# A change to a kernel

A Trainium2 kernel in Tile. Each change is traced through the code before it is run; then its result is given, and at the end why.

## The inputs

From the reference program:

~~~python
D_MODEL = 2048
BATCH = 1
SEQ = 512
DEPTH = 1
HEAD_DIM = 128
D_MIX = D_MODEL
A_HEADS = (D_MIX // 2) // HEAD_DIM
A_KV_HEADS = 2
A_WINDOW = 128
A_BLOCK = 128
B_HEADS = (D_MIX // 2) // HEAD_DIM
DILATED_PATTERNS = ((128, 1), (512, 4), (2048, 16))
B_BLOCK = 64
ROT_DIM = HEAD_DIM // 4
ROPE_THETA = 500000.0
D_FF = 4 * D_MODEL
PLE_DIM = 256
ALPHA = (2.0 * DEPTH) ** 0.25
BETA = (8.0 * DEPTH) ** -0.25
LN_EPS = 1e-5
RMS_EPS = 1e-6
NEG_INF = -1e30
A_Q = A_HEADS * HEAD_DIM
A_KV = A_KV_HEADS * HEAD_DIM
B_QKV = B_HEADS * HEAD_DIM
D_IN = A_Q + 2 * A_KV + 3 * B_QKV
kernel_name = "hybrid_window_gqa_dilated_attn_deepnorm"
_first_inputs = setup_inputs
_narrow_inputs = setup_inputs
~~~

The reference program's inputs, by name, type and shape:

~~~text
x: float32 [1, 512, 2048]
p: float32 [1, 1, 512, 256]
positions: int32 [1, 512]
w_in: float32 [1, 2048, 4608]
sink_a: float32 [1, 8]
gn_a: float32 [1, 1024]
gn_b: float32 [1, 1024]
w_o: float32 [1, 2048, 2048]
ln1_g: float32 [1, 2048]
ln1_b: float32 [1, 2048]
w1: float32 [1, 2048, 8192]
w2: float32 [1, 8192, 2048]
w_ple: float32 [1, 256, 2048]
w_ple_gate: float32 [1, 2048, 2048]
ln2_g: float32 [1, 2048]
ln2_b: float32 [1, 2048]
~~~

## The kernel

This version passes the check below. Parts that the changes do not touch are left out, as marked.

~~~python
import math
from contextlib import ExitStack
import numpy as np
import concourse.bass as bass
import concourse.tile as tile
from concourse import mybir
from concourse.masks import make_identity
from concourse._compat import with_exitstack
F32 = mybir.dt.float32
R32 = mybir.dt.float32r
I32 = mybir.dt.int32
AF = mybir.ActivationFunctionType
ALU = mybir.AluOpType
P = 128
S = 512
D = 2048
NT = D // P
HD = 128
NQ = S // P
FF = 8192
FC = 1024
NFC = FF // FC
PLE = 256
ALPHA = 2.0 ** 0.25
LN_EPS = 1e-5
RMS_EPS = 1e-6
NEG = -1e30
SCALE = HD ** -0.5
THETA = 500000.0
PAT = ((128, 1), (512, 4), (2048, 16))
WIN = 128
@with_exitstack
def block_kernel(ctx: ExitStack, tc: tile.TileContext, xT, pT, positions, w_in, w_o, w_gate, w_ple,
                 w1, w2, vecs, lnb, sink, mask_a, mask_b, rot, out):
    nc = tc.nc
    const = ctx.enter_context(tc.tile_pool(name="const", bufs=1))
    st = ctx.enter_context(tc.tile_pool(name="st", bufs=4))
    dr = ctx.enter_context(tc.tile_pool(name="dr", bufs=1, space=bass.MemoryType.DRAM))
    tpc = tc.tile_pool(name="tp", bufs=1)
    tp = tpc.__enter__()
    p1 = tc.tile_pool(name="p1", bufs=1)
# ... lines 42 to 44 left out
    psc = tc.tile_pool(name="ps", bufs=4, space=bass.MemoryType.PSUM)
    ps = psc.__enter__()
    def t_f(name, tag, dt=F32, rows=P):
        pl, n = pool[tag]
        return pl.tile([rows, S], dt, name=name, tag=tag, bufs=n)
    def bank(name="u", bufs=4):
        return ps.tile([P, S], F32, name=name, tag=name, bufs=bufs)
    def split(src, name, tag):
        hi = t_f(name + "h", tag, R32)
        lo = t_f(name + "l", tag, R32)
        nc.scalar.activation(hi, src, AF.Copy)
        nc.vector.tensor_tensor(lo, src, hi.bitcast(F32), op=ALU.subtract)
        return hi, lo
    def mm3(o, w, a, start, stop, n0=0, n1=S):
        wh, wl = w
        ah, al = a
        nc.tensor.matmul(o, wh, ah, start=start, stop=False)
        nc.tensor.matmul(o, wh, al, start=False, stop=False)
        nc.tensor.matmul(o, wl, ah, start=False, stop=stop)
    def raw_load(src):
        raw = tp.tile([P, 1024], F32, name="raw", tag="raw", bufs=RAW)[:, :src.shape[1]]
        nc.sync.dma_start(raw, src)
        return raw
    def piece_mm(o, src, acts, k0, nk):
        wh, wl = split(src, "w", "w")
        for j in range(4):
            k = k0 + j
            c = slice(j * P, (j + 1) * P)
            mm3(o, (wh[:, c], wl[:, c]), (acts[k][0], acts[k][1]), k == 0, k == nk - 1)
    def unit(src, acts, nk=16, mid=None):
        o = bank()
        for g in range(nk // 8):
            raw = raw_load(src[:, g * 1024:(g + 1) * 1024])
            for p in range(2):
                piece_mm(o, raw[:, p * 512:(p + 1) * 512], acts, 8 * g + 4 * p, nk)
            if g == 0 and mid:
                mid()
        return o
    def group(srcs, acts, n, then=None):
        os = [bank() for _ in srcs]
        for g in range(0, 16, 4 * n):
            for u, (o, src) in enumerate(zip(os, srcs)):
                raw = raw_load(src[:, g * P:(g + 4 * n) * P])
                if then:
                    then(g, u)
                for p in range(n):
                    piece_mm(o, raw[:, p * 512:(p + 1) * 512], acts, g + 4 * p, 16)
        return os
    ident = const.tile([P, P], F32, name="ident")
    make_identity(nc, ident)
    ones = const.tile([P, 1], F32, name="ones")
    nc.vector.memset(ones, 1.0)
    vec = const.tile([P, 5, NT], F32, name="vec")
    nsink = const.tile([P, 8], F32, name="nsink")
    snk = const.tile([P, 8], F32, name="snk")
    ma = ph1.tile([P, 640], F32, name="ma")
    mb = ph1.tile([P, 896], F32, name="mb")
# ... lines 102 to 104 left out
    def load_x(g, u):
        for k in x_at.get((g, u), ()):
            r = t_f("xr", "e")
            nc.sync.dma_start(r, xT[k])
            x_hl[k] = split(r, "x", "x")
# ... lines 110 to 115 left out
    cosr = ph1.tile([32, S], F32, name="cosr")
    sinr = ph1.tile([32, S], F32, name="sinr")
    rc = const.tile([32, 2], F32, name="rc")
# ... lines 119 to 125 left out
    qf = t_f("qf", "e", F32, 32)
# ... lines 127 to 131 left out
        nc.vector.tensor_scalar(qf, ang, lim, None, op0=op)
# ... lines 133 to 138 left out
    nc.vector.tensor_tensor(qf, qf, ang, op=ALU.max)
# ... lines 140 to 143 left out
    def rope_split(o):
        raw = t_f("qr", "q")
        nc.scalar.activation(raw, o, AF.Copy)
        sw = t_f("sw", "q", F32, 32)
        nc.vector.stream_shuffle(sw, raw[:32], swap)
        nc.vector.tensor_tensor(sw, sw, sinr, op=ALU.mult)
        nc.vector.tensor_tensor(raw[:32], raw[:32], cosr, op=ALU.mult)
        nc.vector.tensor_tensor(raw[:32], raw[:32], sw, op=ALU.add)
        return split(raw, "q", "q")
    def v_copy(o):
        raw = t_f("vr", "q")
        nc.scalar.activation(raw, o, AF.Copy)
        return raw
    def v_split(raw):
        pt = bank("s")
        for i in range(NQ):
            nc.tensor.transpose(pt[:, i * P:(i + 1) * P], raw[:, i * P:(i + 1) * P], ident)
        return split(pt, "v", "q")
    SPAN = {True: [(0, NQ)] * NQ, False: [(0, 2), (0, 3), (1, 3), (2, 2)]}
    KEYS = {True: [(b, 0, NQ) for b in range(NQ)],
            False: [(0, 0, 2), (3, 2, 4), (1, 0, 3), (2, 1, 4)]}
    class Head:
        def __init__(self, h, wide):
            self.h, self.wide = h, wide
            self.mask = mb if wide else ma
        def scores(self, q, k):
            wide = self.wide
            mx = st.tile([P, NQ], F32, name="mx")
# ... lines 172 to 182 left out
            nm = st.tile([P, NQ], F32, name="nm")
            if wide:
                nc.vector.tensor_scalar(nm, mx, -SCALE, None, op0=ALU.mult)
            else:
                h = self.h
                nc.vector.tensor_scalar(nm, mx, -SCALE, nsink[:, h:h + 1], op0=ALU.mult, op1=ALU.min)
                es = st.tile([P, NQ], F32, name="es")
                nc.scalar.activation(es, nm, AF.Exp, bias=snk[:, h:h + 1])
            den = st.tile([P, NQ], F32, name="den")
            rd = st.tile([P, NQ], F32, name="rd")
# ... lines 193 to 199 left out
        def turn(self):
            self.p = ph, pl = ph1.tile([P, NQ, S], R32, name="ph"), ph1.tile([P, NQ, S], R32, name="pl")
            for i, (k0, nk) in enumerate(SPAN[self.wide]):
                pt = bank("s").rearrange("p (a b) -> p a b", b=P)[:, :nk]
                for j in range(nk):
                    nc.tensor.transpose(pt[:, j], self.e[i][:, j * P:(j + 1) * P], ident)
                c = slice(i * P, (i + 1) * P)
                nc.scalar.activation(ph[:, k0:k0 + nk, c], pt, AF.Copy)
                nc.vector.tensor_tensor(pl[:, k0:k0 + nk, c], pt, ph[:, k0:k0 + nk, c].bitcast(F32),
                                        op=ALU.subtract)
        def values(self, v, ss):
# ... lines 211 to 222 left out
            else:
                sq = t_f("sq", "e")
                nc.scalar.activation(sq, o, AF.Square)
                nc.vector.tensor_tensor(ss, ss, sq, op=ALU.add)
            return ot, ss
    def col_sums(o, src, i0):
        for i in range(NQ):
            nc.tensor.matmul(o[:, i0 + i:i0 + i + 1], src[:, i * P:(i + 1) * P], ones,
                             start=True, stop=True)
    def rsqrt(r, v):
        n = list(v.shape)
        a = st.tile(n, I32, name="ra")
        nc.vector.tensor_scalar(a, v.bitcast(I32), 1, None, op0=ALU.arith_shift_right)
        nc.vector.tensor_scalar(r.bitcast(I32), a, -1.0, float(0x5F3759DF), op0=ALU.mult, op1=ALU.add)
        t = st.tile(n, F32, name="rt")
        for _ in range(3):
            nc.vector.tensor_tensor(t, r, r, op=ALU.mult)
            nc.vector.scalar_tensor_tensor(t, t, -0.5, v, op0=ALU.mult, op1=ALU.mult)
            nc.vector.scalar_tensor_tensor(r, t, 1.5, r, op0=ALU.add, op1=ALU.mult)
    def spread(o, cols):
        for i in range(NQ):
            nc.tensor.matmul(o[:, i * P:(i + 1) * P], cols[:, i:i + 1].to_broadcast([P, P]), ident,
                             start=True, stop=True)
    def rms_stats(ss):
        so = bank("s")
        col_sums(so, ss, 0)
        v = st.tile([P, NQ], F32, name="v")
        nc.vector.tensor_scalar(v, so[:, :NQ], 1.0 / 1024, RMS_EPS, op0=ALU.mult, op1=ALU.add)
        r = st.tile([P, NQ], F32, name="r")
        rsqrt(r, v)
        return r
    def rms_scale(ots, r, g0):
        ro = bank("s")
        spread(ro, r)
        rb = t_f("rb", "ss")
        nc.scalar.activation(rb, ro, AF.Copy)
        for j, ot in enumerate(ots):
            nc.vector.scalar_tensor_tensor(ot, ot, vec[:, 0, g0 + j:g0 + j + 1], rb, op0=ALU.mult, op1=ALU.mult)
    oA, oB = [], []
    ssA = ssB = None
# ... lines 263 to 265 left out
    H, Q = [], []
    def early(h):
        if h == 0:
            vA.extend(v_split(r) for r in rA)
        if h >= 2:
            H[h - 2].turn()
        if 1 <= h <= 8:
            H.append(Head(h - 1, False))
            H[-1].scores(Q[h - 1], kA[(h - 1) // 4])
    def late(h):
        nonlocal ssA
        ot, ssA = H[h].values(vA[h // 4], ssA)
        oA.append(ot)
    for h in range(8):
        o = unit(w_in[4 + h], x_hl, 16, lambda: early(h))
        Q.append(rope_split(o))
        if h >= 2:
            late(h - 2)
    V = None
    for h in range(8):
        w = w_in[12 + 3 * h:15 + 3 * h]
        hd = Head(h, True)
        def k_mid():
            nonlocal V
            if h == 0:
                early(8)
            else:
                V = v_split(V)
        def q_mid():
            nonlocal rA
            if h == 0:
                early(9)
            if h == 1:
                rA = rms_stats(ssA)
        k = rope_split(unit(w[0], x_hl, 16, k_mid))
        if h == 0:
            late(6)
        else:
            last.turn()
        q = rope_split(unit(w[1], x_hl, 16, q_mid))
        if h == 0:
            late(7)
        else:
            ot, ssB = last.values(V, ssB)
            oB.append(ot)
        o = unit(w[2], x_hl, 16, (lambda: hd.scores(q, k)) if h < 7 else None)
        V = v_copy(o)
        last = hd
        if h == 1:
            rms_scale(oA, rA, 0)
# ... lines 316 to 318 left out
    for j in range(NT):
        o = unit(w_o[0, j], yA, 8)
        a = t_f("acc", "o")
        nc.gpsimd.dma_start(a, xT[j])
        nc.vector.scalar_tensor_tensor(a, a, ALPHA, o, op0=ALU.mult, op1=ALU.add)
        acc.append(a)
        if j == 0:
            V = v_split(V)
        if j == 2:
            hd.turn()
        if j == 4:
            ot, ssB = hd.values(V, ssB)
            oB.append(ot)
        if j == 5:
            rB = rms_stats(ssB)
        if j == 6:
            rms_scale(oB, rB, 8)
            yB = [split(ot, "y", "x") for ot in oB]
    p1.__exit__(None, None, None)
    p2 = tc.tile_pool(name="ph2", bufs=1)
    ph2 = p2.__enter__()
    pool.update({"f": (ph2, 4), "r": (ph2, 5), "n": (ph2, 8), "p": (ph2, 4)})
    def mean_of(tiles):
        s1 = t_f("s1", "n")
        nc.vector.tensor_tensor(s1, tiles[0], tiles[1], op=ALU.add)
        for z in tiles[2:]:
            nc.vector.tensor_tensor(s1, s1, z, op=ALU.add)
        so = bank("s")
        col_sums(so, s1, 0)
        m = st.tile([P, NQ], F32, name="m")
        nc.vector.tensor_scalar(m, so[:, :NQ], 1.0 / (P * len(tiles)), None, op0=ALU.mult)
        mo = bank("s")
        spread(mo, m)
        c = t_f("c", "n")
        nc.scalar.activation(c, mo, AF.Copy)
        return c
    class Norm:
        def __init__(self, z):
            self.z, self.c = z, None
        def add(self, j, o):
            z = self.z[j]
            nc.vector.tensor_tensor(z, z, o, op=ALU.add)
            if j == 3:
                self.c = mean_of(self.z[:4])
                for i in range(4):
                    self.shift(i)
                    self.take(i)
            elif j > 3:
                self.take(j)
            if 3 <= j < NT - 1:
                self.shift(j + 1)
        def shift(self, j):
            nc.vector.tensor_tensor(self.z[j], self.z[j], self.c, op=ALU.subtract)
        def take(self, j):
            z = self.z[j]
            if j == 0:
                self.s1, self.s2 = t_f("s1", "n"), t_f("s2", "n")
                nc.scalar.activation(self.s2, z, AF.Square)
                return
            sq = t_f("sq", "r")
            nc.scalar.activation(sq, z, AF.Square)
            nc.vector.tensor_tensor(self.s1, self.z[0] if j == 1 else self.s1, z, op=ALU.add)
            nc.vector.tensor_tensor(self.s2, self.s2, sq, op=ALU.add)
        def stats(self):
            so = bank("s")
            col_sums(so, self.s1, 0)
            col_sums(so, self.s2, NQ)
            m = st.tile([P, NQ], F32, name="m")
            nc.vector.tensor_scalar(m, so[:, :NQ], 1.0 / D, None, op0=ALU.mult)
            self.m, ms = bank("s"), t_f("ms", "n")
            spread(self.m, m)
            nc.scalar.activation(ms, self.m, AF.Copy)
            for j in range(NT):
                if j not in ON_VECTOR:
                    nc.gpsimd.tensor_tensor(self.z[j], self.z[j], ms, op=ALU.subtract)
            v = st.tile([P, NQ], F32, name="v")
            nc.vector.tensor_scalar(v, so[:, NQ:2 * NQ], 1.0 / D, LN_EPS, op0=ALU.mult, op1=ALU.add)
            mm = st.tile([P, NQ], F32, name="mm")
            nc.vector.tensor_tensor(mm, m, m, op=ALU.mult)
            nc.vector.tensor_tensor(v, v, mm, op=ALU.subtract)
            r = st.tile([P, NQ], F32, name="r")
            rsqrt(r, v)
            self.r = bank("s")
            spread(self.r, r)
        def norm(self, j, g):
            z = self.z[j]
            if j in ON_VECTOR:
                tc.keep_in_program_order(nc.vector.tensor_tensor(z, z, self.m, op=ALU.subtract))
            nc.vector.scalar_tensor_tensor(z, z, vec[:, g, j:j + 1], self.r, op0=ALU.mult, op1=ALU.mult)
            return z, vec[:, g + 1, j:j + 1]
    h_d = dr.tile([NT, P, S], F32, name="h_d")
    ple_d = dr.tile([NQ, 4, P, S], F32, name="ple_d")
    z_d = dr.tile([NQ, 4, P, S], F32, name="z_d")
    p1_d = dr.tile([2, 2, P, S], F32, name="p1_d")
    f_d = dr.tile([NFC, 4, P, 4, HS], F32, name="f_d")
    p_hl = []
    for k in range(2):
        r = t_f("pr", "r")
        nc.sync.dma_start(r, pT[k])
        p_hl.append(split(r, "p", "p"))
    n1 = Norm(acc)
    for j in range(NT):
        n1.add(j, unit(w_o[1, j], yB, 8))
    n1.stats()
    for g in range(4):
        raw = raw_load(w_ple[g])
        wk = [split(raw[:, k * S:(k + 1) * S], "w", "w") for k in range(2)]
        for t in range(NQ):
            o = bank()
            c = slice(t * P, (t + 1) * P)
            for k in range(2):
                mm3(o, (p_hl[k][0][:, c], p_hl[k][1][:, c]), wk[k], k == 0, k == 1)
            e = t_f("ple", "f")
            nc.scalar.activation(e, o, AF.Copy)
            nc.scalar.dma_start(ple_d[t, g], e)
    for j in range(NT):
        z, b = n1.norm(j, 1)
        nc.scalar.activation(z, z, AF.Identity, bias=b)
        nc.sync.dma_start(h_d[j], z)
    p2.__exit__(None, None, None)
    tpc.__exit__(None, None, None)
    psc.__exit__(None, None, None)
    spc = tc.tile_pool(name="sp", bufs=2)
    sp = spc.__enter__()
    wpc = tc.tile_pool(name="wp", bufs=1)
    wp = wpc.__enter__()
    ps = ctx.enter_context(tc.tile_pool(name="ps2", bufs=1, space=bass.MemoryType.PSUM))
    def s_group(q11, q12, q21, q22):
        out = []
        def put(p, src):
            hi = sp.tile([P, 4, HS], R32, name=f"s{p}h", tag=f"s{p}h", bufs=2)
            lo = sp.tile([P, 4, HS], R32, name=f"s{p}l", tag=f"s{p}l", bufs=2)
            nc.scalar.activation(hi, src, AF.Copy)
            nc.vector.tensor_tensor(lo, src, hi.bitcast(F32), op=ALU.subtract)
            return hi, lo
        s = {1: put(1, q11), 4: put(4, q22)}
        nc.vector.tensor_tensor(q22, q22, q21, op=ALU.add)
        s[5] = put(5, q22)
        nc.vector.tensor_tensor(q22, q22, q11, op=ALU.subtract)
        s[6] = put(6, q22)
        s[2] = put(2, q12)
        nc.vector.tensor_tensor(q21, q11, q21, op=ALU.subtract)
        s[7] = put(7, q21)
        nc.vector.tensor_tensor(q12, q12, q22, op=ALU.subtract)
        s[3] = put(3, q12)
        return s
    def qtile(name):
        return qp[0].tile([P, 4, HS], F32, name=name, tag=name, bufs=QB[name])
    def w_load(src, tag="wr"):
        t = wp.tile([P, 1024], F32, name=tag, tag=tag, bufs=WB[tag])
        nc.sync.dma_start(t, src)
        return t
    def w_split(t):
        hi = wp.tile([P, 1024], R32, name="wh", tag="wh", bufs=WB["wh"])
        lo = wp.tile([P, 1024], R32, name="wl", tag="wl", bufs=WB["wl"])
        nc.scalar.activation(hi, t, AF.Copy)
        nc.vector.tensor_tensor(lo, t, hi.bitcast(F32), op=ALU.subtract)
        return hi, lo
    def strassen(src, sg, read):
        bank = {c: [ps.tile([P, S], F32, name=f"{c}{t}", tag=f"{c}{t}", bufs=1) for t in range(2)] for c in "cab"}
        t2 = {}
        def prod(p, chain, k, w, first):
            sh, sl = sg[k // 2][p]
            for j in range(2):
                i = 2 * (k % 2) + j
                c = slice(j * S, (j + 1) * S)
                for t in range(2):
                    x = slice(t * P, (t + 1) * P)
                    o = bank[chain][t]
                    nc.tensor.matmul(o, sh[:, i, x], w[0][:, c], start=first and k == 0 and j == 0, stop=False,
                                     skip_group_check=not first)
                    nc.tensor.matmul(o, sl[:, i, x], w[0][:, c], start=False, stop=False, skip_group_check=not first)
                    nc.tensor.matmul(o, sh[:, i, x], w[1][:, c], start=False, stop=k == 3 and j == 1,
                                     skip_group_check=not first)
            if k == 3:
                read(p, bank[chain])
        def phase(order, load):
            ws = {}
            for p, k in order:
                if k not in ws:
                    ws[k] = load(k)
                chain, first = CHAIN[p]
                prod(p, chain, k, ws[k][p](), first)
        def load1(k):
            b11 = w_load(src(k, 0))
            t1 = w_load(src(k, 1))
            t2[k] = w_load(src(k, 3), "wk")
            nc.vector.tensor_tensor(t1, t1, b11, op=ALU.subtract)
            nc.vector.tensor_tensor(t2[k], t2[k], t1, op=ALU.subtract)
            return {1: lambda: w_split(b11), 5: lambda: w_split(t1), 6: lambda: w_split(t2[k])}
        def load2(k):
            b21 = w_load(src(k, 2))
            t3 = w_load(src(k, 1))
            b22 = w_load(src(k, 3))
            nc.vector.tensor_tensor(t3, b22, t3, op=ALU.subtract)
            nc.vector.tensor_tensor(t2[k], b21, t2[k], op=ALU.subtract)
            return {2: lambda: w_split(b21), 7: lambda: w_split(t3), 3: lambda: w_split(b22)}
        phase(((1, 0), (1, 1), (5, 0), (6, 0), (1, 2), (5, 1), (6, 1), (1, 3), (5, 2), (6, 2), (6, 3), (5, 3)), load1)
        phase(((2, 0), (7, 0), (7, 1), (3, 0), (2, 1), (7, 2), (3, 1), (2, 2), (7, 3), (3, 2), (2, 3), (3, 3)), load2)
        phase(((4, 0), (4, 1), (4, 2), (4, 3)), lambda k: {4: lambda: w_split(t2[k])})
    def quarters(done):
        c = {}
        def o_tile(name):
            return op[0].tile([P, S], F32, name=name, tag="co", bufs=OB)
        def read(p, banks):
            for t, b in enumerate(banks):
                if p == 1:
                    c[21, t] = o_tile("c21")
                    nc.scalar.activation(c[21, t], b, AF.Copy)
                elif p == 6:
                    c[12, t] = o_tile("c12")
                    nc.vector.tensor_tensor(c[12, t], c[21, t], b, op=ALU.add)
                elif p == 5:
                    c[22, t] = o_tile("c22")
                    nc.vector.tensor_tensor(c[22, t], c[21, t], b, op=ALU.add)
                elif p == 2:
                    c[11, t] = o_tile("c11")
                    nc.scalar.activation(c[11, t], b, AF.Copy)
                else:
                    q = {7: 22, 3: 12, 4: 21}[p]
                    nc.vector.tensor_tensor(c[q, t], c[q, t], b, op=ALU.add)
            if p in (2, 7, 3, 4):
                q = {2: 11, 7: 22, 3: 12, 4: 21}[p]
                done(q // 10 - 1, q % 10 - 1, [c[q, 0], c[q, 1]])
        return read
    qp = [tc.tile_pool(name="qa", bufs=1)]
    qc = qp[0]
    qp[0] = qc.__enter__()
    sh = []
    for g in range(2):
        q = []
        for th in range(2):
            for kh in range(2):
                x = qtile("qr")
                k0 = 8 * kh + 4 * g
                nc.sync.dma_start(x, h_d[k0:k0 + 4, :, th * HS:(th + 1) * HS].rearrange("k p t -> p k t"))
                q.append(x)
        sh.append(s_group(*q))
    qc.__exit__(None, None, None)
    ob = tc.tile_pool(name="ob", bufs=1)
    op = [ob.__enter__()]
    for c in range(2):
        def gated(th, nh, tiles, c=c):
            n = 2 * c + nh
            for i, g in enumerate(tiles):
                t = 2 * th + i
                e = op[0].tile([P, S], F32, name="pl", tag="ft", bufs=FB)
                nc.scalar.dma_start(e, ple_d[t, n])
                hk = op[0].tile([P, 4, P], F32, name="hk", tag="ft", bufs=FB)
                nc.scalar.dma_start(hk, h_d[4 * n:4 * n + 4, :, t * P:(t + 1) * P].rearrange("k p t -> p k t"))
                pt = ps.tile([P, S], F32, name="pt", tag="pt", bufs=2)
                for b in range(4):
                    nc.tensor.transpose(pt[:, b * P:(b + 1) * P], hk[:, b], ident)
                nc.scalar.activation(g, g, AF.Sigmoid)
                nc.vector.tensor_tensor(g, g, e, op=ALU.mult)
                nc.vector.scalar_tensor_tensor(g, pt, ALPHA, g, op0=ALU.mult, op1=ALU.add)
                nc.scalar.dma_start(z_d[t, n], g)
        strassen(lambda k, q, c=c: w_gate[c, q, k], sh, quarters(gated))
    ob.__exit__(None, None, None)
    ob = tc.tile_pool(name="oc", bufs=1)
    op[0] = ob.__enter__()
    for n in range(NFC):
        def squared(th, nh, tiles, n=n):
            f = op[0].tile([P, 4, HS], F32, name="f", tag="f4", bufs=2)
            for i, x in enumerate(tiles):
                pt = ps.tile([P, 4, P], F32, name="pt", tag="pt", bufs=2)
                for b in range(4):
                    nc.tensor.transpose(pt[:, b], x[:, b * P:(b + 1) * P], ident)
                nc.scalar.activation(f[:, :, i * P:(i + 1) * P], pt, AF.Relu)
            nc.vector.tensor_tensor(f, f, f, op=ALU.mult)
            nc.scalar.dma_start(f_d[n, 2 * th + nh], f)
        strassen(lambda k, q, n=n: w1[n, q, k], sh, quarters(squared))
    ob.__exit__(None, None, None)
    bs = [st.tile([P, 4, nc.vector.BN_STATS_DIM], F32, name=f"bs{t}", bufs=1) for t in range(NQ)]
    gb = []
    def last_sum(c):
        z = {}
        for q in ((0, 1), (1, 1), (0, 0), (1, 0)):
            z[q] = x = qp[0].tile([P, 2, S], F32, name="zl", tag="qr", bufs=QB["qr"])
            nc.scalar.dma_start(x, z_d[2 * q[0]:2 * q[0] + 2, 2 * c + q[1]].rearrange("t p s -> p t s"))
        p1 = [qp[0].tile([P, S], F32, name="p1", tag="ev", bufs=4) for _ in range(2)]
        for t in range(2):
            nc.scalar.dma_start(p1[t], p1_d[c, t])
        def add(q, b, t):
            nc.vector.tensor_tensor(z[q][:, t], z[q][:, t], b, op=ALU.add)
        def read(p, banks):
            q = {1: None, 2: (0, 0), 6: (0, 1), 3: (0, 1), 4: (1, 0), 5: (1, 1), 7: (1, 1)}[p]
            for t, b in enumerate(banks):
                if p == 1:
                    nc.vector.tensor_tensor(p1[t], p1[t], b, op=ALU.add)
                else:
                    add(q, b, t)
            if p == 1:
                for q in ((0, 1), (1, 1), (1, 0)):
                    for t in range(2):
                        add(q, p1[t], t)
            if p in (2, 7, 3, 4):
                for t in range(2):
                    nc.vector.bn_stats(bs[2 * q[0] + t][:, 2 * c + q[1]], z[q][:, t])
                if c == 0:
                    nc.scalar.dma_start(z_d[2 * q[0]:2 * q[0] + 2, q[1]].rearrange("t p s -> p t s"), z[q])
            if c == 1 and p == 5:
                for n in range(2):
                    gb.append([])
                    for i in range(2):
                        x = sp.tile([P, 1024], F32, name="gb", tag=("s5h", "s5l")[i], bufs=2)
                        off = lnb.offset + i * D + n * 1024
                        nc.sync.dma_start(x, bass.AP(tensor=lnb.tensor, offset=off, ap=[[0, P], [1, 1024]]))
                        gb[n].append(x)
            if c == 1 and p in (3, 4):
                finish(0 if p == 3 else 1, z)
        return read
    def finish(th, z):
        for i in range(2):
            t = 2 * th + i
            x = sp.tile([P, 2, S], F32, name="zf", tag=("s1h", "s1l")[th], bufs=2)
            nc.sync.dma_start(x, z_d[t, 0:2].rearrange("n p s -> p n s"))
            mv = st.tile([P, nc.vector.BN_AGGR_DIM], F32, name="mv")
            nc.vector.bn_aggr(mv, bs[t])
            v = st.tile([P, 1], F32, name="v")
            nc.vector.tensor_scalar(v, mv[:, 1:2], LN_EPS, None, op0=ALU.add)
            r = st.tile([P, 1], F32, name="r")
            rsqrt(r, v)
            rows = slice(t * P, (t + 1) * P)
            for y, n, k in ((x.rearrange("p n s -> p (n s)"), 0, 2), (z[th, 0][:, i], 2, 1), (z[th, 1][:, i], 3, 1)):
                c = slice(n * S, (n + k) * S)
                g, b = gb[n // 2]
                o = slice((n % 2) * S, (n % 2 + k) * S)
                nc.vector.scalar_tensor_tensor(y, y, mv[:, 0:1], g[:, o], op0=ALU.subtract, op1=ALU.mult)
                nc.vector.scalar_tensor_tensor(y, y, r, b[:, o], op0=ALU.mult, op1=ALU.add)
                nc.sync.dma_start(out[rows, c], y)
    qc = tc.tile_pool(name="qb", bufs=1)
    qp[0] = qc.__enter__()
    for m in range(NFC // 2):
        sf = []
        for g in range(2):
            q = []
            for i in range(4):
                x = qtile("qr")
                nc.scalar.dma_start(x, f_d[2 * m + g, i])
                q.append(x)
            sf.append(s_group(*q))
        for c in range(2):
            if m == NFC // 2 - 1:
                strassen(lambda k, q, m=m, c=c: w2[m, c, q, k], sf, last_sum(c))
                continue
            def read(p, banks, m=m, c=c):
                for t, b in enumerate(banks):
                    e = qp[0].tile([P, S], F32, name="ev", tag="ev", bufs=4)
                    nc.scalar.activation(e, b, AF.Copy)
                    if p == 1:
                        if m == 0:
                            nc.gpsimd.dma_start(p1_d[c, t], e)
                        else:
                            nc.gpsimd.dma_start(p1_d[c, t], e, accum_op=ALU.add)
                        continue
                    th, nh = {2: (0, 0), 6: (0, 1), 3: (0, 1), 4: (1, 0), 5: (1, 1), 7: (1, 1)}[p]
                    nc.gpsimd.dma_start(z_d[2 * th + t, 2 * c + nh], e, accum_op=ALU.add)
            strassen(lambda k, q, m=m, c=c: w2[m, c, q, k], sf, read)
    qc.__exit__(None, None, None)
    wpc.__exit__(None, None, None)
    spc.__exit__(None, None, None)
HS = S // 2
QB = {"qr": 4}
WB = {"wr": 7, "wk": 4, "wh": 3, "wl": 3}
OB = 8
FB = 4
CHAIN = {1: ("c", True), 2: ("c", False), 6: ("a", True), 7: ("a", False), 4: ("a", False), 5: ("b", True),
         3: ("b", False)}
ON_VECTOR = (0, 4, 8, 12)
W_SLOTS = 10
RAW = 4
PI2 = []
_r = 2 * math.pi
for _b in (4, 12, 20):
    _c = math.floor(_r * 2.0 ** _b) / 2.0 ** _b if _b < 20 else float(np.float32(_r))
    PI2.append(_c)
    _r -= _c
PI_LO = float(np.nextafter(np.float32(math.pi), np.float32(0)))
def _units(w, kt):
    n = w.shape[1] // P
    return np.ascontiguousarray(w.reshape(kt, P, n, P).transpose(2, 1, 0, 3)).reshape(n, P, kt * P)
def _quarters(w, rows):
    n = w.shape[1] // 1024
    t = w.reshape(-1, P, n, 2, S)
    t = np.stack([t[r] for r in rows])
    t = t.reshape(2, -1, 2, P, n, 2, S).transpose(4, 0, 5, 1, 3, 2, 6)
    return np.ascontiguousarray(t).reshape(n, 4, -1, P, 1024)
def _constants():
    p = np.arange(P)[:, None]
    d = np.arange(640)[None, :] - 256 - p
    ma = np.where(np.abs(d) <= WIN, 0.0, NEG).astype(np.float32)
    d = np.arange(896)[None, :] - 384 - p
    n = sum(((d % r == 0) & (np.abs(d) <= w // 2)).astype(np.int64) for w, r in PAT)
    mb = np.where(n > 0, np.log(np.maximum(n, 1)) / SCALE, NEG).astype(np.float32)
    f = (THETA ** (-np.arange(0, 32, 2, dtype=np.float64) / 32)).astype(np.float32)
    rot = np.stack([np.concatenate([f, f]), np.repeat(np.float32([-1, 1]), 16)], axis=1)
    return ma, mb, np.ascontiguousarray(rot)
def kernel(x, p, positions, w_in, sink_a, gn_a, gn_b, w_o, ln1_g, ln1_b, w1, w2, w_ple, w_ple_gate,
           ln2_g, ln2_b):
    import concourse.bacc as _bacc
    from concourse.bass_utils import run_bass_kernel_spmd as _run
    a = {k: np.asarray(v) for k, v in locals().items() if not k.startswith("_")}
    cols = [1024, 1280, 1152, 1408] + [128 * h for h in range(8)]
    for h in range(8):
# ... lines 724 to 727 left out
    halves = [np.arange(8), np.arange(8, 16)]
    w2 = []
    for m in range(NFC // 2):
        rows = [np.concatenate([16 * m + 8 * g + 4 * kh + np.arange(4) for g in range(2)]) for kh in range(2)]
        w2.append(_quarters(a["w2"][0], rows))
    gn = np.concatenate([a["gn_a"][0], a["gn_b"][0]])
    vecs = np.stack([v.reshape(NT, P).T for v in
                     (gn, a["ln1_g"][0], a["ln1_b"][0], a["ln2_g"][0], a["ln2_b"][0])], axis=1)
    ma, mb, rot = _constants()
    arrays = {
# ... lines 738 to 741 left out
        "w_o": wo,
        "w_gate": _quarters(a["w_ple_gate"][0], halves),
        "w_ple": wple.reshape(4, P, 1024),
        "w1": _quarters(a["w1"][0], halves),
        "w2": np.stack(w2),
        "vecs": vecs,
        "lnb": np.stack([a["ln2_g"][0], a["ln2_b"][0]]),
# ... lines 749 to 753 left out
    arrays = {f"in_{k}": np.ascontiguousarray(v) for k, v in arrays.items()}
    nc = _bacc.Bacc("TRN2", target_bir_lowering=False, num_devices=1)
    args = [nc.dram_tensor(k, v.shape, mybir.dt.from_np(v.dtype), kind="ExternalInput").ap()
            for k, v in arrays.items()]
    out = nc.dram_tensor("out_0", (S, D), F32, kind="ExternalOutput").ap()
# ... lines 759 to 761 left out
    got = r.results[0]["out_0"]
    return np.ascontiguousarray(got).reshape(1, S, D)
~~~

## The check

Each version is built for the chip and then run in the instruction-level simulator with its race detector on. The run must end, and the outputs must be finite and agree with the reference within bounds. A version can fail by a data race, a semaphore race, a deadlock, NaN or inf, wrong values, a read of memory that it has not written, or a refusal by the build. The simulator fills memory that was never written with NaN and refuses most reads of bytes that still belong to an earlier tile. Tile gives a tile its slot at its first write; tiles of one tag take their slots in the order in which the code first writes them, while other ready work may be reordered; a deadlock over slots is found when the kernel is built.

## Change 1, to the kernel above

~~~diff
--- before.py
+++ after.py
@@ -442,31 +442,47 @@
     sp = spc.__enter__()
     wpc = tc.tile_pool(name="wp", bufs=1)
     wp = wpc.__enter__()
+    opc = tc.tile_pool(name="op", bufs=1)
+    op = opc.__enter__()
     ps = ctx.enter_context(tc.tile_pool(name="ps2", bufs=1, space=bass.MemoryType.PSUM))
-    def s_group(q11, q12, q21, q22):
-        out = []
+    def o_tile(name, shape=(P, 2, S)):
+        return op.tile(list(shape), F32, name=name, tag="o", bufs=OB)
+    def factors(load, sg):
+        q = {}
         def put(p, src):
             hi = sp.tile([P, 4, HS], R32, name=f"s{p}h", tag=f"s{p}h", bufs=2)
             lo = sp.tile([P, 4, HS], R32, name=f"s{p}l", tag=f"s{p}l", bufs=2)
             nc.scalar.activation(hi, src, AF.Copy)
             nc.vector.tensor_tensor(lo, src, hi.bitcast(F32), op=ALU.subtract)
-            return hi, lo
-        s = {1: put(1, q11), 4: put(4, q22)}
-        nc.vector.tensor_tensor(q22, q22, q21, op=ALU.add)
-        s[5] = put(5, q22)
-        nc.vector.tensor_tensor(q22, q22, q11, op=ALU.subtract)
-        s[6] = put(6, q22)
-        s[2] = put(2, q12)
-        nc.vector.tensor_tensor(q21, q11, q21, op=ALU.subtract)
-        s[7] = put(7, q21)
-        nc.vector.tensor_tensor(q12, q12, q22, op=ALU.subtract)
-        s[3] = put(3, q12)
-        return s
-    def qtile(name):
-        return qp[0].tile([P, 4, HS], F32, name=name, tag=name, bufs=QB[name])
+            sg[p] = hi, lo
+        def get(*ks):
+            for k in ks:
+                q[k] = load(k)
+        def a1():
+            get(0, 2, 3)
+            put(1, q[0])
+        def a2():
+            nc.vector.tensor_tensor(q[3], q[3], q[2], op=ALU.add)
+            put(5, q[3])
+        def a3():
+            nc.vector.tensor_tensor(q[3], q[3], q[0], op=ALU.subtract)
+            put(6, q[3])
+        def b1():
+            get(1)
+            put(2, q[1])
+        def b2():
+            get(0, 2)
+            nc.vector.tensor_tensor(q[2], q[0], q[2], op=ALU.subtract)
+            put(7, q[2])
+        def b3():
+            get(3)
+            nc.vector.tensor_tensor(q[1], q[1], q[3], op=ALU.subtract)
+            nc.vector.tensor_tensor(q[1], q[1], q[2], op=ALU.add)
+            put(3, q[1])
+        return [a1, a2, a3], [b1, b2, b3, lambda: put(4, q[3])]
     def w_load(src, tag="wr"):
         t = wp.tile([P, 1024], F32, name=tag, tag=tag, bufs=WB[tag])
-        nc.sync.dma_start(t, src)
+        (nc.sync if tag == "wr" else nc.gpsimd).dma_start(t, src)
         return t
     def w_split(t):
         hi = wp.tile([P, 1024], R32, name="wh", tag="wh", bufs=WB["wh"])
@@ -474,31 +490,25 @@
         nc.scalar.activation(hi, t, AF.Copy)
         nc.vector.tensor_tensor(lo, t, hi.bitcast(F32), op=ALU.subtract)
         return hi, lo
-    def strassen(src, sg, read):
-        bank = {c: [ps.tile([P, S], F32, name=f"{c}{t}", tag=f"{c}{t}", bufs=1) for t in range(2)] for c in "cab"}
+    def strassen(src, sg, read, between={}):
+        bank = {c: ps.tile([P, 2, S], F32, name=c, tag=c, bufs=1) for c in "cab"}
         t2 = {}
         def prod(p, chain, k, w, first):
             sh, sl = sg[k // 2][p]
+            skip = not first
             for j in range(2):
                 i = 2 * (k % 2) + j
                 c = slice(j * S, (j + 1) * S)
                 for t in range(2):
                     x = slice(t * P, (t + 1) * P)
-                    o = bank[chain][t]
+                    o = bank[chain][:, t]
                     nc.tensor.matmul(o, sh[:, i, x], w[0][:, c], start=first and k == 0 and j == 0, stop=False,
-                                     skip_group_check=not first)
-                    nc.tensor.matmul(o, sl[:, i, x], w[0][:, c], start=False, stop=False, skip_group_check=not first)
+                                     skip_group_check=skip)
+                    nc.tensor.matmul(o, sl[:, i, x], w[0][:, c], start=False, stop=False, skip_group_check=skip)
                     nc.tensor.matmul(o, sh[:, i, x], w[1][:, c], start=False, stop=k == 3 and j == 1,
-                                     skip_group_check=not first)
+                                     skip_group_check=skip)
             if k == 3:
                 read(p, bank[chain])
-        def phase(order, load):
-            ws = {}
-            for p, k in order:
-                if k not in ws:
-                    ws[k] = load(k)
-                chain, first = CHAIN[p]
-                prod(p, chain, k, ws[k][p](), first)
         def load1(k):
             b11 = w_load(src(k, 0))
             t1 = w_load(src(k, 1))
@@ -513,105 +523,106 @@
             nc.vector.tensor_tensor(t3, b22, t3, op=ALU.subtract)
             nc.vector.tensor_tensor(t2[k], b21, t2[k], op=ALU.subtract)
             return {2: lambda: w_split(b21), 7: lambda: w_split(t3), 3: lambda: w_split(b22)}
-        phase(((1, 0), (1, 1), (5, 0), (6, 0), (1, 2), (5, 1), (6, 1), (1, 3), (5, 2), (6, 2), (6, 3), (5, 3)), load1)
-        phase(((2, 0), (7, 0), (7, 1), (3, 0), (2, 1), (7, 2), (3, 1), (2, 2), (7, 3), (3, 2), (2, 3), (3, 3)), load2)
-        phase(((4, 0), (4, 1), (4, 2), (4, 3)), lambda k: {4: lambda: w_split(t2[k])})
+        n = 0
+        for order, load in PHASES:
+            ws = {}
+            load = {1: load1, 2: load2, 3: lambda k: {4: lambda: w_split(t2[k])}}[load]
+            for p, k in order:
+                for f in between.get(n, ()):
+                    f()
+                if k not in ws:
+                    ws[k] = load(k)
+                prod(p, CHAIN[p][0], k, ws[k][p](), CHAIN[p][1])
+                n += 1
     def quarters(done):
         c = {}
-        def o_tile(name):
-            return op[0].tile([P, S], F32, name=name, tag="co", bufs=OB)
-        def read(p, banks):
-            for t, b in enumerate(banks):
-                if p == 1:
-                    c[21, t] = o_tile("c21")
-                    nc.scalar.activation(c[21, t], b, AF.Copy)
-                elif p == 6:
-                    c[12, t] = o_tile("c12")
-                    nc.vector.tensor_tensor(c[12, t], c[21, t], b, op=ALU.add)
-                elif p == 5:
-                    c[22, t] = o_tile("c22")
-                    nc.vector.tensor_tensor(c[22, t], c[21, t], b, op=ALU.add)
-                elif p == 2:
-                    c[11, t] = o_tile("c11")
-                    nc.scalar.activation(c[11, t], b, AF.Copy)
-                else:
-                    q = {7: 22, 3: 12, 4: 21}[p]
-                    nc.vector.tensor_tensor(c[q, t], c[q, t], b, op=ALU.add)
+        def read(p, b):
+            if p == 1:
+                c[21] = o_tile("c21")
+                nc.scalar.activation(c[21], b, AF.Copy)
+            elif p == 6:
+                c[12] = o_tile("c12")
+                nc.vector.tensor_tensor(c[12], c[21], b, op=ALU.add)
+            elif p == 5:
+                c[22] = o_tile("c22")
+                nc.vector.tensor_tensor(c[22], c[21], b, op=ALU.add)
+            elif p == 2:
+                c[11] = o_tile("c11")
+                nc.scalar.activation(c[11], b, AF.Copy)
+            else:
+                q = {7: 22, 3: 12, 4: 21}[p]
+                nc.vector.tensor_tensor(c[q], c[q], b, op=ALU.add)
             if p in (2, 7, 3, 4):
                 q = {2: 11, 7: 22, 3: 12, 4: 21}[p]
-                done(q // 10 - 1, q % 10 - 1, [c[q, 0], c[q, 1]])
+                done(q // 10 - 1, q % 10 - 1, c[q])
         return read
-    qp = [tc.tile_pool(name="qa", bufs=1)]
-    qc = qp[0]
-    qp[0] = qc.__enter__()
-    sh = []
-    for g in range(2):
-        q = []
-        for th in range(2):
-            for kh in range(2):
-                x = qtile("qr")
-                k0 = 8 * kh + 4 * g
-                nc.sync.dma_start(x, h_d[k0:k0 + 4, :, th * HS:(th + 1) * HS].rearrange("k p t -> p k t"))
-                q.append(x)
-        sh.append(s_group(*q))
-    qc.__exit__(None, None, None)
-    ob = tc.tile_pool(name="ob", bufs=1)
-    op = [ob.__enter__()]
+    def load_h(g):
+        def load(i):
+            th, kh = i // 2, i % 2
+            k0 = 8 * kh + 4 * g
+            x = o_tile("qh", (P, 4, HS))
+            nc.sync.dma_start(x, h_d[k0:k0 + 4, :, th * HS:(th + 1) * HS].rearrange("k p t -> p k t"))
+            return x
+        return load
+    def load_f(n):
+        def load(i):
+            x = o_tile("qf", (P, 4, HS))
+            nc.scalar.dma_start(x, f_d[n, i])
+            return x
+        return load
+    sh = [{}, {}]
+    early, late = zip(*(factors(load_h(g), sh[g]) for g in range(2)))
+    for f in early[0]:
+        f()
+    mid = {1: early[1][:1], 2: early[1][1:2], 3: early[1][2:], 5: late[0][:1], 6: late[0][1:2], 7: late[0][2:3],
+           8: late[0][3:], 9: late[1][:1], 10: late[1][1:2], 11: late[1][2:3], 12: late[1][3:]}
     for c in range(2):
-        def gated(th, nh, tiles, c=c):
+        def gated(th, nh, g, c=c):
             n = 2 * c + nh
-            for i, g in enumerate(tiles):
-                t = 2 * th + i
-                e = op[0].tile([P, S], F32, name="pl", tag="ft", bufs=FB)
-                nc.scalar.dma_start(e, ple_d[t, n])
-                hk = op[0].tile([P, 4, P], F32, name="hk", tag="ft", bufs=FB)
-                nc.scalar.dma_start(hk, h_d[4 * n:4 * n + 4, :, t * P:(t + 1) * P].rearrange("k p t -> p k t"))
+            e = o_tile("pl")
+            nc.scalar.dma_start(e, ple_d[2 * th:2 * th + 2, n].rearrange("t p s -> p t s"))
+            hk = o_tile("hk", (P, 4, HS))
+            nc.scalar.dma_start(hk, h_d[4 * n:4 * n + 4, :, th * HS:(th + 1) * HS].rearrange("k p t -> p k t"))
+            nc.scalar.activation(g, g, AF.Sigmoid)
+            nc.vector.tensor_tensor(g, g, e, op=ALU.mult)
+            for i in range(2):
                 pt = ps.tile([P, S], F32, name="pt", tag="pt", bufs=2)
                 for b in range(4):
-                    nc.tensor.transpose(pt[:, b * P:(b + 1) * P], hk[:, b], ident)
-                nc.scalar.activation(g, g, AF.Sigmoid)
-                nc.vector.tensor_tensor(g, g, e, op=ALU.mult)
-                nc.vector.scalar_tensor_tensor(g, pt, ALPHA, g, op0=ALU.mult, op1=ALU.add)
-                nc.scalar.dma_start(z_d[t, n], g)
-        strassen(lambda k, q, c=c: w_gate[c, q, k], sh, quarters(gated))
-    ob.__exit__(None, None, None)
-    ob = tc.tile_pool(name="oc", bufs=1)
-    op[0] = ob.__enter__()
+                    nc.tensor.transpose(pt[:, b * P:(b + 1) * P], hk[:, b, i * P:(i + 1) * P], ident)
+                nc.vector.scalar_tensor_tensor(g[:, i], pt, ALPHA, g[:, i], op0=ALU.mult, op1=ALU.add)
+            nc.scalar.dma_start(z_d[2 * th:2 * th + 2, n].rearrange("t p s -> p t s"), g)
+        strassen(lambda k, q, c=c: w_gate[c, q, k], sh, quarters(gated), mid if c == 0 else {})
+    sf = [{}, {}]
+    early, late = zip(*(factors(load_f(g), sf[g]) for g in range(2)))
     for n in range(NFC):
-        def squared(th, nh, tiles, n=n):
-            f = op[0].tile([P, 4, HS], F32, name="f", tag="f4", bufs=2)
-            for i, x in enumerate(tiles):
+        def squared(th, nh, x, n=n):
+            f = o_tile("f", (P, 4, HS))
+            for i in range(2):
                 pt = ps.tile([P, 4, P], F32, name="pt", tag="pt", bufs=2)
                 for b in range(4):
-                    nc.tensor.transpose(pt[:, b], x[:, b * P:(b + 1) * P], ident)
+                    nc.tensor.transpose(pt[:, b], x[:, i, b * P:(b + 1) * P], ident)
                 nc.scalar.activation(f[:, :, i * P:(i + 1) * P], pt, AF.Relu)
             nc.vector.tensor_tensor(f, f, f, op=ALU.mult)
             nc.scalar.dma_start(f_d[n, 2 * th + nh], f)
-        strassen(lambda k, q, n=n: w1[n, q, k], sh, quarters(squared))
-    ob.__exit__(None, None, None)
+        last = {24: early[0], 26: early[1]}
+        strassen(lambda k, q, n=n: w1[n, q, k], sh, quarters(squared), last if n == NFC - 1 else {})
     bs = [st.tile([P, 4, nc.vector.BN_STATS_DIM], F32, name=f"bs{t}", bufs=1) for t in range(NQ)]
     gb = []
     def last_sum(c):
         z = {}
         for q in ((0, 1), (1, 1), (0, 0), (1, 0)):
-            z[q] = x = qp[0].tile([P, 2, S], F32, name="zl", tag="qr", bufs=QB["qr"])
+            z[q] = x = o_tile("zl")
             nc.scalar.dma_start(x, z_d[2 * q[0]:2 * q[0] + 2, 2 * c + q[1]].rearrange("t p s -> p t s"))
-        p1 = [qp[0].tile([P, S], F32, name="p1", tag="ev", bufs=4) for _ in range(2)]
-        for t in range(2):
-            nc.scalar.dma_start(p1[t], p1_d[c, t])
-        def add(q, b, t):
-            nc.vector.tensor_tensor(z[q][:, t], z[q][:, t], b, op=ALU.add)
-        def read(p, banks):
-            q = {1: None, 2: (0, 0), 6: (0, 1), 3: (0, 1), 4: (1, 0), 5: (1, 1), 7: (1, 1)}[p]
-            for t, b in enumerate(banks):
-                if p == 1:
-                    nc.vector.tensor_tensor(p1[t], p1[t], b, op=ALU.add)
-                else:
-                    add(q, b, t)
+        p1 = o_tile("p1")
+        nc.scalar.dma_start(p1, p1_d[c].rearrange("t p s -> p t s"))
+        def read(p, b):
             if p == 1:
+                nc.vector.tensor_tensor(p1, p1, b, op=ALU.add)
                 for q in ((0, 1), (1, 1), (1, 0)):
-                    for t in range(2):
-                        add(q, p1[t], t)
+                    nc.vector.tensor_tensor(z[q], z[q], p1, op=ALU.add)
+                return
+            q = {2: (0, 0), 6: (0, 1), 3: (0, 1), 4: (1, 0), 5: (1, 1), 7: (1, 1)}[p]
+            nc.vector.tensor_tensor(z[q], z[q], b, op=ALU.add)
             if p in (2, 7, 3, 4):
                 for t in range(2):
                     nc.vector.bn_stats(bs[2 * q[0] + t][:, 2 * c + q[1]], z[q][:, t])
@@ -647,42 +658,43 @@
                 nc.vector.scalar_tensor_tensor(y, y, mv[:, 0:1], g[:, o], op0=ALU.subtract, op1=ALU.mult)
                 nc.vector.scalar_tensor_tensor(y, y, r, b[:, o], op0=ALU.mult, op1=ALU.add)
                 nc.sync.dma_start(out[rows, c], y)
-    qc = tc.tile_pool(name="qb", bufs=1)
-    qp[0] = qc.__enter__()
-    for m in range(NFC // 2):
-        sf = []
-        for g in range(2):
-            q = []
-            for i in range(4):
-                x = qtile("qr")
-                nc.scalar.dma_start(x, f_d[2 * m + g, i])
-                q.append(x)
-            sf.append(s_group(*q))
+    NM = NFC // 2
+    for m in range(NM):
+        if m < NM - 1:
+            nsf = [{}, {}]
+            nearly, nlate = zip(*(factors(load_f(2 * m + 2 + g), nsf[g]) for g in range(2)))
         for c in range(2):
-            if m == NFC // 2 - 1:
-                strassen(lambda k, q, m=m, c=c: w2[m, c, q, k], sf, last_sum(c))
-                continue
-            def read(p, banks, m=m, c=c):
-                for t, b in enumerate(banks):
-                    e = qp[0].tile([P, S], F32, name="ev", tag="ev", bufs=4)
-                    nc.scalar.activation(e, b, AF.Copy)
-                    if p == 1:
-                        if m == 0:
-                            nc.gpsimd.dma_start(p1_d[c, t], e)
-                        else:
-                            nc.gpsimd.dma_start(p1_d[c, t], e, accum_op=ALU.add)
-                        continue
-                    th, nh = {2: (0, 0), 6: (0, 1), 3: (0, 1), 4: (1, 0), 5: (1, 1), 7: (1, 1)}[p]
-                    nc.gpsimd.dma_start(z_d[2 * th + t, 2 * c + nh], e, accum_op=ALU.add)
-            strassen(lambda k, q, m=m, c=c: w2[m, c, q, k], sf, read)
-    qc.__exit__(None, None, None)
+            mid = {}
+            if c == 0:
+                steps = [f for k in range(4) for f in (late[0][k], late[1][k])]
+                mid = {1 + n: [f] for n, f in enumerate(steps)}
+            elif m < NM - 1:
+                steps = [f for k in range(3) for f in (nearly[0][k], nearly[1][k])]
+                mid = {13 + 2 * n: [f] for n, f in enumerate(steps)}
+            def read(p, b, m=m, c=c):
+                e = o_tile("ev")
+                nc.scalar.activation(e, b, AF.Copy)
+                if p == 1:
+                    nc.gpsimd.dma_start(p1_d[c].rearrange("t p s -> p t s"), e,
+                                        accum_op=ALU.bypass if m == 0 else ALU.add)
+                    return
+                th, nh = {2: (0, 0), 6: (0, 1), 3: (0, 1), 4: (1, 0), 5: (1, 1), 7: (1, 1)}[p]
+                nc.gpsimd.dma_start(z_d[2 * th:2 * th + 2, 2 * c + nh].rearrange("t p s -> p t s"), e,
+                                    accum_op=ALU.add)
+            strassen(lambda k, q, m=m, c=c: w2[m, c, q, k], sf, read if m < NM - 1 else last_sum(c), mid)
+        if m < NM - 1:
+            sf, late = nsf, nlate
+    opc.__exit__(None, None, None)
     wpc.__exit__(None, None, None)
     spc.__exit__(None, None, None)
 HS = S // 2
-QB = {"qr": 4}
 WB = {"wr": 7, "wk": 4, "wh": 3, "wl": 3}
-OB = 8
-FB = 4
+OB = 6
+PHASES = (
+    (((1, 0), (1, 1), (5, 0), (6, 0), (1, 2), (5, 1), (6, 1), (1, 3), (5, 2), (6, 2), (6, 3), (5, 3)), 1),
+    (((2, 0), (7, 0), (7, 1), (3, 0), (2, 1), (7, 2), (3, 1), (2, 2), (7, 3), (3, 2), (2, 3), (3, 3)), 2),
+    (((4, 0), (4, 1), (4, 2), (4, 3)), 3),
+)
 CHAIN = {1: ("c", True), 2: ("c", False), 6: ("a", True), 7: ("a", False), 4: ("a", False), 5: ("b", True),
          3: ("b", False)}
 ON_VECTOR = (0, 4, 8, 12)
~~~

### Trace

1. Hunks in diff order.
- Pools: pool `op` (bufs=1) is opened once; `o_tile` puts every tile under tag "o", `OB = 6`, default shape (P, 2, S).
- `s_group` becomes `factors`: steps a1-a3 and b1-b3 plus a lambda. Operands load through `get` into tag "o"; results go to tags s1..s7 h/l, bufs=2.
- `w_load`: tag "wk" now goes on the gpsimd queue.
- `strassen`: three PSUM tiles [P, 2, S] (tags c, a, b) replace six; `between` maps a product number n to steps run before that product.
- `quarters`, `gated`, `squared`: both 128-token blocks `t` of a quarter in one tile.
- `load_h`, `load_f`, `mid`, `last`: schedules of factor steps.
- `last_sum`: four `zl` tiles and one `p1` tile, all in tag "o".
- Final loop: `late` steps during c == 0, `nearly` steps during c == 1; DMA with `ALU.bypass` or add.
- Constants: `QB`, `FB` removed, `OB` 8 to 6, `PHASES` added.

2. SBUF space. A "o" tile is 2·512·4 = 4096 bytes per partition, also as [P, 4, HS] (4·256·4). Six make 24,576. Before: `qr` 4·4096 + `ev` 4·2048 = 24,576 in the last phase; `co` 8·2048 + `ft` 4·2048 = 24,576 in the gate phase; `co` 16,384 + `f4` 8192 = 24,576 in the w1 phase. The other pools keep their sizes, so the total does not grow.

3. PSUM. Each of c, a, b is 4096 bytes, two banks; with `pt` bufs=2 that is 6 + 2 = 8 banks. Each matmul writes `bank[chain][:, t]`, 512 fp32, one bank. Does `start` for t=1 clear t=0? The Trainium skill's PSUM page limits the clear to one 2 KiB bank, and the two t lie in different banks. A read of [P, 2, S] spans two banks; the skill's page of advanced details says one instruction may read several banks. Closed.

4. Factor algebra. a2 gives A22+A21, a3 subtracts A11, b2 gives A11−A21. b3 gives A12 − A22 + (A11−A21), equal to the old `q12 - q22`, where `q22` then held A22+A21−A11. `get(3)` in b3 reloads A22, so `put(4, q[3])` stores the plain A22. Values agree up to rounding.

5. Does each factor exist before its product in the first gate run? (1,2) is n=4 and needs sg[1][1], put at n=1. (5,2) is n=8, put at n=2. (6,2) is n=9, put at n=3. (2,0) is n=12 with sg[0][2] at n=5; (7,0) n=13 with n=6; (2,2) n=19 with n=9; phase 3 starts at n=24, s4 puts at n=8 and n=12. Each dictionary entry is present.

6. Slots in that run. c21 comes after n=7; then q1 (9), q0, q2 and c12 (10), q3 (11): six. c22 is the seventh and takes q0's slot, freed by b2's subtraction, which depends only on earlier work. Later, c21, c12, c22, `pl`, `hk` make five. No cycle here.

7. Last w1 run. `last = {24: early[0], 26: early[1]}`. At n=24 the held result is c21, with c12 and `f` draining. Each a-sequence takes three slots and releases them by a3. Tags s1, s5, s6 were last read by n=11, so their slots free. Passes.

8. First trip, m=0, c=0. Steps at n=1..8: q1 of g0, q1 of g1, (q0,q2) g0, (q0,q2) g1: six tiles by n=4. q3 of g0 at n=5 takes the slot of g0's q0, free after b2. The `ev` of product 1 at n=7 follows b3 of both groups, which frees q1 and q2. For c=1, a1 of both groups takes six by n=15; a2 at 17 and 19 frees two before the `ev` at n=20, and a3 at 21 frees more. Earlier `ev` tiles drain by DMA. Passes with nothing to spare, since factor operands alone reach six.

9. Last trip, m = NM−1 = 3, c = 0. The call is `strassen(..., sf, read if m < NM - 1 else last_sum(c), mid)`. The argument `last_sum(0)` runs before `strassen`, so five "o" tiles are first written ahead of all steps: zl for (0,1), (1,1), (0,0), (1,0), and p1. Is `mid` empty on this trip? No: `if c == 0:` has no test on m, and `late` is the `nlate` built at m=2, whose steps have not run. So eight late steps must fit into one free slot plus releases.

10. Run by hand.
- n=1: b1 of g0 loads q1 into slot 6. It is held until b3 of g0 (`tensor_tensor(q[1], q[1], q[3]...)`, then `put(3, q[1])`).
- n=2: b1 of g1 loads q1, a seventh tile. Can p1 free? Its last use is in `if p == 1`, after (1,3) at n=7. Products 1, 5, 6 use factors made at m=2, c=1 and `load1` weights, so they can run ahead of the blocked step, and p1's slot goes to this q1.
- n=3: b2 of g0 calls `get(0, 2)`, two more tiles. The six holders are now the four zl, q1 of g0 and q1 of g1.

11. Can any holder release without q0 of g0?
- Both q1 tiles end in b3. There `get(3)` comes behind these tiles in the same tag's first-write order, and the sum needs `q[2]` from b2. Blocked.
- zl (1,1) ends at p=7, needing s7 from b2. zl (0,1) ends at p=3, needing s3 from b3. zl (1,0) ends at p=4, needing s4, put after b3. Blocked.
- zl (0,0) ends at p=2, and s2 of both groups is ready. Could all of (2,k) run early, being on chain c alone?

12. That last question turns on `w_split`: `wh` and `wl` have 3 slots each and are first written in code order: (2,0), (7,0), (7,1), (3,0), (2,1), ... The wh tiles of (7,0) and (7,1) cannot be released, since those matmuls read `sg[0][7]`, which b2 has not produced. (3,0) takes the third slot after (2,0) frees it and waits for s3. The split for (2,1) has no slot. So (2,3) cannot run, and zl (0,0) stays held.

13. The cycle is closed: q0 of g0 waits for an "o" slot; each holder waits, directly or through tag `wh`, for b3 or for a product that needs s7, s3 or s4; those need q0 of g0. Reordering ready work does not open it, since one q0 slot gained would require (2,3), which is behind (7,0) in tag `wh`.

14. Remaining places. `early` and `late` are rebound only after the earlier functions of those names have served. `nearly` is used only where m < NM−1. The "wk" loads moved to gpsimd, and the z_d and p1_d transfers there, are ordered by Tile's own dependencies. `ALU.bypass` at m=0 makes p1_d a plain write.

15. Weighing: the layouts, algebra and earlier slot schedules hold. The certain fault is the over-subscription of tag "o" at m=3, c=0: five sum tiles first written ahead of the late factor operands, four of them still held beside these, with six slots. It depends on no timing and is met while the kernel is scheduled at build. The forecast is a deadlock over slots.

Verdict before the run: it deadlocks (chance of passing: 4 in 100).

### Result

The version deadlocked.

~~~text
DeadlockException: Deadlock detected!
Tile gb_16593 (needed by I-16594, InstDMACopy from kernel.py::637) is waiting for a slot of tag 's5h' of pool 'sp' (bufs=2); all of that tag's slots are held by s5h_15526, s5h_15571.
Tile gb_16595 (needed by I-16596, InstDMACopy from kernel.py::637) is waiting for a slot of tag 's5l' of pool 'sp' (bufs=2); all of that tag's slots are held by s5l_15527, s5l_15572.
Tile wk_16367 (needed by I-16368, InstDMACopy from kernel.py::485) is waiting for a slot of tag 'wk' (without tag= or offset=, a tile's tag is its name) of pool 'wp' (bufs=4); all of that tag's slots are held by wk_15766, wk_15796, wk_15876, wk_15952.
Tile qf_15838 (needed by I-15839, InstDMACopy from kernel.py::570) is waiting for a slot of tag 'o' of pool 'op' (bufs=6); all of that tag's slots are held by qf_15786, qf_15816, zl_15749, zl_15751, zl_15753, zl_15755.
Tile wh_16126 (needed by I-16128, InstActivation from kernel.py::490) is waiting for a slot of tag 'wh' (without tag= or offset=, a tile's tag is its name) of pool 'wp' (bufs=3); all of that tag's slots are held by wh_16070, wh_16094, wh_16110.
Tile wr_16202 (needed by I-16203, InstDMACopy from kernel.py::485) is waiting for a slot of tag 'wr' (without tag= or offset=, a tile's tag is its name) of pool 'wp' (bufs=7); all of that tag's slots are held by wr_16086, wr_16090, wr_16142, wr_16144, wr_16146, wr_16198, wr_16200.
If the tiles on a line above must be live at the same time, raise bufs= for their tag or give some of them another tag.
  line 771, in kernel: with tile.TileContext(nc) as tc:
~~~

## Trying a fix

Steps 9 to 13 found this: tag 'o' with six slots holds zl_15749, zl_15751, zl_15753, zl_15755, qf_15786 and qf_15816, so qf_15838, the q0 of group 0, waits; the wh, wr, wk and gb lines follow. The sum tiles must be first written later.

~~~diff
--- before.py
+++ after.py
@@ -611,11 +611,11 @@
     def last_sum(c):
         z = {}
-        for q in ((0, 1), (1, 1), (0, 0), (1, 0)):
-            z[q] = x = o_tile("zl")
-            nc.scalar.dma_start(x, z_d[2 * q[0]:2 * q[0] + 2, 2 * c + q[1]].rearrange("t p s -> p t s"))
-        p1 = o_tile("p1")
-        nc.scalar.dma_start(p1, p1_d[c].rearrange("t p s -> p t s"))
         def read(p, b):
             if p == 1:
+                for q in ((0, 1), (1, 1), (0, 0), (1, 0)):
+                    z[q] = x = o_tile("zl")
+                    nc.scalar.dma_start(x, z_d[2 * q[0]:2 * q[0] + 2, 2 * c + q[1]].rearrange("t p s -> p t s"))
+                p1 = o_tile("p1")
+                nc.scalar.dma_start(p1, p1_d[c].rearrange("t p s -> p t s"))
                 nc.vector.tensor_tensor(p1, p1, b, op=ALU.add)
                 for q in ((0, 1), (1, 1), (1, 0)):
~~~

Product 1 is read first, after n=7. By then both b3 steps and the first put of factor 4 stand earlier in the code, so only q3 of group 1 may remain: with four zl and one p1 that makes exactly six, and its put at n=8 needs no further o slot. The c=1 trip has no factor steps. Space totals stay the same. The remaining risk is a race or wrong value that the deadlock hid, which appears small. Chance of passing: 86 in 100.

The patched version passed the check.

The pass confirms that first writing the five sum tiles in `read` at `p == 1` removes the cycle, and shows no race or wrong value hidden behind it in the simulator; the patched version was not run on a chip. It cures the fault for the check and keeps the interleaved factor steps. In code order the loads of the sums now stand after product 1, in both c trips, although c = 1 has no factor steps on the last trip.

## Why change 1 failed

The rule that decides the case is Tile's, and the check's text states it: tiles of one tag are first written in code order, so a tile waits for a slot that must come free through work that does not depend on that tile. Before the change, `s_group` had made every factor before `last_sum(c)` was evaluated. The factor operands' `qr` slots could thus be released by earlier code alone, although the `zl` tiles used the same tag.

On a chip. The build stops while the instructions are being ordered, so no program exists and nothing reaches a chip.

The trace in hindsight. Steps 9 to 13 hold and decided the case: the early evaluation of `last_sum(0)`, the `if c == 0:` without a test on m, and the six holders, with `p1` already gone as step 10 worked out. Step 12 settles step 11's question whether all of (2,k) could run early: tag `wh` stops them. The patched version keeps the schedules of steps 6 to 8, and its pass shows that they build without a deadlock.

To carry over. When loads are moved into steps between products, add up for each tag, on every kind of trip, the tiles first written before those steps, including those made while a call's arguments are evaluated, and every operand held across the steps. Then check that some holder can end without the next tile in order.
